# A change to a kernel

A Trainium2 kernel in raw Bass. Each change is traced through the code before it is run; then its result is given, and at the end why.

## The inputs

From the reference program:

~~~python
D_MODEL = 1024
BATCH = 1
SEQ = 512
DEPTH = 2
EPS = 1e-6
D_FF = 4 * D_MODEL
N_EVEN = (DEPTH + 1) // 2
N_ODD = DEPTH // 2
CHUNK = 128
BLOCK_Q = 128
REL_BUCKETS = 32
REL_MAX_DIST = 128
N_BIAS_HEADS = 8
SSD_D_INNER = D_MODEL
SSD_HEAD_DIM = 64
SSD_HEADS = SSD_D_INNER // SSD_HEAD_DIM
SSD_GROUPS = 4
SSD_STATE = 128
SSD_CONV = 4
SSD_CONV_CH = SSD_D_INNER + 2 * SSD_GROUPS * SSD_STATE
DIFF_HEADS = N_BIAS_HEADS
DIFF_HEAD_DIM = D_MODEL // (2 * DIFF_HEADS)
DIFF_QK = DIFF_HEADS * 2 * DIFF_HEAD_DIM
DIFF_V = DIFF_HEADS * 2 * DIFF_HEAD_DIM
EVEN_SPLITS = (SSD_D_INNER, SSD_CONV_CH, SSD_HEADS, DIFF_QK, DIFF_QK, DIFF_V)
EVEN_IN = sum(EVEN_SPLITS)
EVEN_MIX = SSD_D_INNER + DIFF_V
RET_HEADS = 4
RET_QK_DIM = 128
RET_V_DIM = 256
ROPE_BASE = 10000.0
SWA_HEADS = N_BIAS_HEADS
SWA_KV_HEADS = 2
SWA_HEAD_DIM = 64
WINDOW = 128
ODD_IN = sum(ODD_SPLITS)
ODD_MIX = RET_HEADS * RET_V_DIM + SWA_HEADS * SWA_HEAD_DIM
HEAD_DIM = 64
N_GDN = 6
N_NSA = 6
N_NSA_KV = 2
def setup_inputs(seed=0):
    out = dict(first_inputs(seed))
    for name, value in second_inputs(seed + 1).items():
        if name != "x":
            out[name + "_2"] = value
    return out
def setup_inputs(seed=0):
    import zlib
    import numpy as np
    out = dict(_drawn_inputs(seed))
    spreads = {}
    factors = {'e_conv_b': 5.192,
     'e_D': 8.0,
     'o_sinks': 8.0,
     'ln_mix_2': 6.505,
     'gdn_norm_2': 23.199,
     'nsa_pe_k_2': 8.0,
     'nsa_norm_2': 64.0,
     'sb_norm_2': 64.0,
     'ln_ffn_2': 8.0,
     'ln_ple_2': 64.0,
     'ple_norm_2': 184.601,
     'ln_final_2': 170.0,
     'nsa_pe_v_2': 8.0}
    for name, (base, spread) in spreads.items():
        noise = np.random.default_rng([zlib.crc32(name.encode()), seed]).standard_normal(out[name].shape)
        drawn = base * np.exp(spread * noise) if base else spread * noise
        out[name] = jnp.asarray(drawn.astype(out[name].dtype))
    for name, factor in factors.items():
        out[name] = (out[name] * factor).astype(out[name].dtype)
    return out
~~~

## The kernel

This version passes the check below. Parts that the changes do not touch are left out, as marked.

~~~python
from contextlib import ExitStack, contextmanager
import numpy as np
import concourse.bass as bass
from concourse import mybir
P = 128
F32 = mybir.dt.float32
F32R = mybir.dt.float32r
I32 = mybir.dt.int32
ACT = mybir.ActivationFunctionType
ALU = mybir.AluOpType
AX = mybir.AxisListType.X
D = 1024
DT = D // P
S = 512
TC = S // P
EPS = 1e-6
NEG = -1e30
COLS = 512
SLOTS = 2
# ... lines 20 to 37 left out
    for order, (program, begin, length) in enumerate(threads):
        waiting.append([begin, order, begin, length, program(eng)])
    while waiting:
        first = min(waiting, key=lambda thread: thread[:2])
# ... lines 42 to 47 left out
    def __init__(self, begin, length):
        self.begin, self.length = begin, length
        self.programs = {"sync": None, "tensor": None, "vector": None, "scalar": None, "gpsimd": None}
# ... lines 51 to 61 left out
    def __init__(self, k):
        self.k, self.nc = k, k.nc
        self.stack = ExitStack()
        self.held = []
        self.lanes = []
    def __enter__(self):
        return self
    def sbuf(self, name, shape):
        return self.stack.enter_context(self.k.sbuf(name, shape))
    def psum(self, name, shape):
        return self.stack.enter_context(self.k.psum(name, shape))
    def semaphores(self, lane, names):
        made = [self.stack.enter_context(self.nc.semaphore(f"{lane}_{name}")) for name in names.split()]
        self.held += made
        return made
    def lane(self, begin, length):
        self.lanes.append(Lane(begin, length))
        return self.lanes[-1]
# ... lines 80 to 86 left out
                def _(sp):
                    weave(sp, self.threads("sync"))
                @block.tensor
                def _(pe):
                    weave(pe, self.threads("tensor"))
                @block.vector
                def _(dve):
                    weave(dve, self.threads("vector"))
                @block.scalar
                def _(act):
                    weave(act, self.threads("scalar"))
                @block.gpsimd
                def _(pool):
                    weave(pool, self.threads("gpsimd"))
# ... lines 101 to 128 left out
    row, col = i[:, None] % HD, np.arange(HD)[None, :]
# ... lines 130 to 133 left out
    first = (row // 2 == col // 2)
# ... lines 135 to 141 left out
    def __init__(self, nc):
        self.nc = nc
        self.named = {}
        self.at = {}
# ... lines 146 to 148 left out
    def sbuf(self, name, shape, dtype=F32):
        return self.nc.sbuf_tensor(self.unique(name), shape, dtype)
# ... lines 151 to 153 left out
def split_input(k):
    with k.sbuf("h_hi", [P, DT, S]) as k.h_hi, k.sbuf("h_lo", [P, DT, S]) as k.h_lo:
        yield
def bias_window(rows, head, heads, at, width, n=S + P):
# ... lines 158 to 165 left out
    ring = flat[:, 0:8 * D].rearrange("p (u n) -> p u n", u=4)
    x_rows = flat[:, 8 * D:12 * D].rearrange("p (c n) -> p c n", c=TC)
    sq = flat[:, 12 * D:16 * D].rearrange("p (f n) -> p f n", f=DT)
    acc, rstd = scratch[:, 0:2 * D], scratch[:, 3 * D:3 * D + S]
    at = 2 * D
    vec_rows = scratch[:, at:at + 3 * P].rearrange("p (g n) -> p g n", g=3)
    at = 3 * D + S
    tab = scratch[0:REL_BUCKETS, at:at + HEADS + S]
    values, near = scratch[0:HEADS, at + 2 * S:at + 3 * S + P], scratch[0:HEADS, 6 * D:6 * D + BAND + P]
    at = 5 * D + S
# ... lines 176 to 191 left out
        banks = r.psum("opening_banks", [P, 8, S])
# ... lines 193 to 197 left out
        lane = r.lane(0.0, 1.0)
# ... lines 199 to 305 left out
def modulation_lane(k, r, lane, name, a, blocks, ring, acc, time_of, taken):
# ... lines 307 to 311 left out
    def _(sp):
        for n in range(CHUNKS):
            b, c = divmod(n, DT)
            s, part = blocks[b]
# ... lines 316 to 344 left out
        for (s, part), wait in zip(blocks, done):
# ... lines 346 to 352 left out
def shift_lane(k, r, lane, name, gain, shift, rstd, temp, split=True):
    nc = k.nc
    (scaled, hi_done, h_ready) = r.semaphores(name, "scaled hi_done h_ready")
    @lane.scalar
    def _(act):
        for f in range(DT):
            yield 0.8 + 1.4 * f
            act.wait_ge(scaled, f + 1)
            nc.scalar.activation(k.h_hi[:, f, :].bitcast(F32R), temp[:, f, :], ACT.Identity, bias=shift(f)).then_inc(hi_done, 1)
# ... lines 362 to 382 left out
def norm_into(k, gain, shift=None, whole=None):
# ... lines 384 to 391 left out
    ):
        hT = normed if whole is None else whole
# ... lines 394 to 408 left out
        def _(pe):
            for f in range(DT):
                pe.wait_ge(squared, f + 1)
                last = nc.tensor.matmul(stat[:, :], k.at["ones"], hT[:, f, :], start=(f == 0), stop=(f == DT - 1))
            last.then_inc(stat_done, 1)
        @block.vector
        def _(dve):
            dve.wait_ge(rstd_done, 1)
            for f in range(DT):
                nc.vector.scalar_tensor_tensor(hT[:, f, :], k.xT[:, f, :], gain(f), rstd[:, :],
                                               ALU.mult, ALU.mult).then_inc(scaled, 1)
            if whole is None:
                for f in range(DT):
                    dve.wait_ge(hi_done, f + 1)
                    keep_lo(nc, k.h_lo[:, f, :], hT[:, f, :], k.h_hi[:, f, :])
def inverse_root(k, act, out, log, total, scale, log_done, nth=1):
    nc = k.nc
    nc.scalar.activation(log, total, ACT.Ln, bias=k.at["eps"][0:log.shape[0], :], scale=scale).then_inc(log_done, 1)
    act.wait_ge(log_done, nth)
    return nc.scalar.activation(out, log, ACT.Exp, scale=-0.5)
def copy_out(nc, engine, dst, src, scale=None):
    if engine == "act":
        return nc.scalar.activation(dst, src, ACT.Copy, scale=1.0 if scale is None else scale)
# ... lines 432 to 435 left out
CONV = 4
XBC_T = 16
# ... lines 438 to 448 stand in the diff
        inverse_root(k, act, rstd, log_ms, stat, 1.0 / D, log_done).then_inc(rstd_done, 1)
        for f in range(DT):
            yield 0.6 + 0.04 * f
            act.wait_ge(scaled, f + 1)
            if shift is None:
                step = keep_hi(nc, k.h_hi[:, f, :], hT[:, f, :])
            else:
                step = nc.scalar.activation(k.h_hi[:, f, :].bitcast(F32R), hT[:, f, :], ACT.Identity, bias=shift(f))
            step.then_inc(hi_done, 1)
    @lane.tensor
# ... lines 459 to 469 stand in the diff
            yield 0.6 + 0.04 * f
            if f < DT:
                nc.vector.scalar_tensor_tensor(hT[:, f, :], k.xT[:, f, :], gain(f), rstd, ALU.mult, ALU.mult).then_inc(scaled, 1)
            if f:
                dve.wait_ge(hi_done, f)
# ... lines 475 to 479 left out
                step.then_inc(h_ready, 1)
    return h_ready
class Item:
    def __init__(self, kind, load, at, width, out, chunks=(), scale=None, tile=0, func=None, moving=None, ready=(), each=()):
        self.kind, self.load, self.at, self.width, self.out = kind, load, at, width, out
        self.chunks, self.scale, self.tile, self.func, self.moving, self.ready, self.each = chunks, scale, tile, func, moving, ready, each
# ... lines 486 to 492 stand in the diff
    widths = [sum(width for _, width in pieces) for pieces in ranges]
    n_parts = [-(-width // P) for width in widths]
    parts_before = [sum(n_parts[:n]) for n in range(len(ranges) + 1)]
# ... lines 496 to 499 left out
    (landed0, landed1, hi_done, lo_done, item_done, even_freed, odd_freed, tap_done, second_done, third_done, conv_done, silu_done,
     rows_out, feat_out) = r.semaphores(
        "items", "landed0 landed1 hi_done lo_done item_done even_freed odd_freed tap_done second_done third_done conv_done silu_done "
# ... lines 503 to 518 stand in the diff
    def view(m):
        item = items[m]
        if item.kind == "rows":
# ... lines 522 to 529 left out
    def leave(engine, m):
# ... lines 531 to 535 left out
        else:
            step = copy_out(nc, engine, item.out, view(m), item.scale)
        return step.then_inc(freed[m % 2], 1)
# ... lines 539 to 544 stand in the diff
            at = 0
            for col, width in pieces:
                sp.dma_start(ring[:, n % 2, :, at:at + width], views[n][:, :, bass.ds(col, width)]).then_inc(landed[n % 2], 16)
                at += width
    @lane.tensor
    def _(pe):
        for m, item in enumerate(items):
            yield item.begin
            if m >= 2:
                pe.wait_ge(freed[m % 2], m // 2)
# ... lines 555 to 585 left out
    def _(act):
        steps = [(split_time(part), 0, part) for part in range(len(parts))]
        for m, item in enumerate(items):
            end = item.begin + item.length
            if item.kind == "conv":
                steps += [(end, 2, m), (end + 3.0, 3, m)]
            elif owner(m) == "act":
                steps.append((end, 1, m))
        for time, what, n in in_order(steps):
# ... lines 595 to 601 stand in the diff
            elif what == 1:
                act.wait_ge(item_done, n + 1)
                leave("act", n)
            elif what == 2:
                act.wait_ge(item_done, n + 1)
                nc.scalar.activation(items[n].out, banks[:, n % 2, :], ACT.Copy, scale=tap(items[n].tile, 3)).then_inc(tap_done, 1)
            else:
# ... lines 609 to 613 left out
                step.then_inc(silu_done, 1)
    @lane.vector
    def _(dve):
        steps = [(split_time(part) + 0.1, 0, part) for part in range(len(parts))]
        for m, item in enumerate(items):
            end = item.begin + item.length
# ... lines 620 to 643 left out
def ssd_steps_lane(k, r, early, lane, a, decays, rows, tmp, dt_t, stat, dt_ready):
    nc = k.nc
    H = SSD_HEADS
# ... lines 647 to 649 left out
    (rows_in, turn_done, step, neg_a, d_copied, exp_done, log_done, exact_done, dt_done, sum_done, steps_ready) = r.semaphores(
        "steps", "rows_in turn_done step neg_a d_copied exp_done log_done exact_done dt_done sum_done steps_ready")
# ... lines 652 to 656 left out
    def _(sp):
        for i, name in enumerate(("e_dt_bias", "e_A_log", "e_D")):
            sp.dma_start(rows[:, i, :], a[name][0].partition_broadcast(P)).then_inc(rows_in, 16)
        yield 0.0
# ... lines 661 to 717 left out
def scan_lane(k, r, lane, xbc, z, decays, scratch, banks, waits, ROUND):
    nc = k.nc
    H, G, R, N = SSD_HEADS, SSD_G, SSD_HEADS // SSD_G, SSD_HEADS * SSD_P
    dt, dt_a, eacs, to_end, total = (decays[:, i, :] for i in range(5))
    x_rows, x_dt, x_end, y, state = (scratch[:, i * N:(i + 1) * N].rearrange("p (h d) -> p h d", h=H) for i in range(5))
    at = 5 * N
# ... lines 724 to 782 left out
                nc.tensor.matmul(banks[:, 4 + g % 2, :], k.at["after"], steps[:, g % 2, :, :], start=True, stop=True).then_inc(seg_done, 1)
# ... lines 784 to 897 left out
HEADS = 8
# ... lines 899 to 910 left out
    bias = r.sbuf("diff_bias", [P, 2, S])
    neg_max, sums, weight = (r.sbuf(name, [P, DEEP_D, 2]) for name in ("diff_max", "diff_sums", "diff_weight"))
    sq, rstd = r.sbuf("diff_sq", [P, S]), r.sbuf("diff_rstd", [P, S])
    logits, turned, out_ps, stat = banks[:, 0:2, :], banks[:, 2, :], banks[:, 3:5, :], banks[:, 5, :]
    (bias_in0, bias_in1, logit_done, shifted, exp_done, recip_done, lam_done, scaled, mixed, turn_done, turn_out, pv_done, sq_done,
     stat_done, log_done, rstd_done, head_done) = r.semaphores(
# ... lines 917 to 1046 left out
class Block:
    def __init__(self, kind, source, tiles, width=COLS, rows=False, evac=None, moving=None, ready=None, pieces=1, gap=0.0, after=None, conv=None, owner=None):
        self.kind, self.source, self.tiles, self.width, self.rows = kind, source, tiles, width, rows
        self.evac, self.moving, self.ready, self.pieces, self.gap, self.after, self.conv = evac, moving, ready, pieces, gap, after, conv
# ... lines 1051 to 1054 left out
        self.begin, self.owner = 0.0, owner
        self.frees = []
        self.leaves = []
    def part(self, x, q):
        if self.kind == "down":
            return x[:, 0:self.tiles * D].rearrange("p (c n) -> p c n", n=D)[:, :, 2 * P * q:2 * P * (q + 1)]
        return x[:, 0:self.tiles * self.width].rearrange("p (c n) -> p c n", n=self.width)[:, 2 * q:2 * q + 2, :]
    def held(self, x, q):
        if self.kind == "down":
# ... lines 1064 to 1074 stand in the diff
        self.landed = (self.landed0, self.landed1)
        self.n_used = 0
        at = begin
        before = 0
# ... lines 1079 to 1084 left out
        self.end = at
# ... lines 1086 to 1094 left out
        before = self.holder(n, q)
# ... lines 1096 to 1098 left out
def weights_lane(ch, lane):
    k, blocks = ch.k, ch.blocks
    nc = k.nc
    @lane.sync
    def _(sp):
        for n, b in enumerate(blocks):
# ... lines 1105 to 1113 left out
            width = whole.shape[2] // b.pieces
# ... lines 1115 to 1131 left out
    def _(dve):
        for n, b in enumerate(blocks):
            for q in range(b.quarters):
                yield ch.split_time(n, q) + 1.1
                dve.wait_ge(ch.hi_done, b.before + q + 1)
                keep_lo(nc, b.held(ch.w_lo, q), ch.raw(n, q), b.held(ch.w_hi, q)).then_inc(ch.lo_done, 1)
def up_lane(ch, lane, name, numbers, first_set, finish_dst=None, owner=None, hooks={}):
    k, nc, out = ch.k, ch.k.nc, ch.out
    blocks = [ch.blocks[n] for n in numbers]
    conv = [b for b in blocks if b.conv is not None]
    (bank_done, act_freed, dve_freed, tap_done, second_done, silu_done, finished, sums_done, sums_out) = ch.r.semaphores(
        name, "bank_done act_freed dve_freed tap_done second_done silu_done finished sums_done sums_out")
    hook_order = sorted(hooks)
    if conv:
        acc = ch.acc
# ... lines 1147 to 1168 left out
    def _(pe):
        for i, b in enumerate(blocks):
            for q in range(b.quarters):
                hi, lo = b.held(ch.w_hi, q), b.held(ch.w_lo, q)
                for j in range(b.js):
# ... lines 1174 to 1192 left out
                    for e in range(2):
# ... lines 1194 to 1198 left out
                        w_hi, w_lo = hi[:, e, :], lo[:, e, :]
# ... lines 1200 to 1270 left out
    blocks = [ch.blocks[n] for n in numbers]
# ... lines 1272 to 1304 left out
    def _(act):
        for i, b in enumerate(blocks):
            yield slot_time(i)
            for wait in source_ready(i) + slots(i)[2]:
                act.wait_ge(*wait)
            keep_hi(nc, slots(i)[0][:, 0:b.tiles, :], source_of(i)).then_inc(m_hi_done, 1)
    @lane.vector
    def _(dve):
        for i, b in enumerate(blocks):
            yield slot_time(i) + (1.9 if i else 1.8)
            dve.wait_ge(m_hi_done, i + 1)
            keep_lo(nc, slots(i)[1][:, 0:b.tiles, :], source_of(i), slots(i)[0][:, 0:b.tiles, :]).then_inc(m_lo_done, 1)
    return y_done
def residual_lane(ch, lane, name, last, y_done, temp, post=None, partial=None):
    k, nc, out = ch.k, ch.k.nc, ch.out
    T0, group = last.begin + last.length, last.quarter / 2
    (added, pool_added, y0_kept, squared, stat_done, log_done, rstd_done, built) = ch.r.semaphores(
        name, "added pool_added y0_kept squared stat_done log_done rstd_done built")
# ... lines 1323 to 1326 left out
        def _(dve):
            for f in range(DT):
                yield y_end(f) + 0.2
                dve.wait_ge(y_done, f + 1)
                nc.vector.tensor_tensor(k.xT[:, f, :], out[:, f, :], k.xT[:, f, :], ALU.add).then_inc(added, 1)
# ... lines 1332 to 1364 left out
    def _(pool):
        for f in on_pool:
            yield built_time(f) + 0.8
            pool.wait_ge(built, f + 1)
            nc.gpsimd.tensor_tensor(k.xT[:, f, :], k.xT[:, f, :], temp[:, f, :], ALU.add).then_inc(pool_added, 1)
# ... lines 1370 to 1382 left out
    def _(pe):
        for f in range(DT):
            yield y_end(f) + 2.0
            pe.wait_ge(squared, f + 1)
            total = nc.tensor.matmul(out[:, 0, :], k.at["ones"], temp[:, f, :], start=(f == 0), stop=(f == DT - 1))
        total.then_inc(stat_done, 1)
    return ready, [built_time(f) + (2.2 if f in on_pool else 1.9) for f in range(DT)]
def chain_norm_lane(ch, lane, name, added, times, temp, stat, gain, shift=None):
    k, nc = ch.k, ch.k.nc
    T1 = times[-1] + 2.4
    (squared, stat_done, log_done, rstd_done, scaled, hi_done, h_ready) = ch.r.semaphores(
        name, "squared stat_done log_done rstd_done scaled hi_done h_ready")
# ... lines 1395 to 1418 left out
        for _ in range(WARM):
# ... lines 1420 to 1438 left out
def even_mixer(k, a, tiles):
# ... lines 1440 to 1442 left out
    with k.sbuf("lam_cols", [P, 2]) as lam_cols, nc.semaphore("bias_kept") as bias_kept:
# ... lines 1444 to 1450 left out
def even_scan(k, a, xbc, qT, kT, scratch):
    nc = k.nc
    w = a["e_w_in"][0]
    with Region(k) as r:
# ... lines 1455 to 1458 left out
        ring = r.sbuf("ring", [P, SLOTS, DT, P])
        w_hi, w_lo = r.sbuf("w_hi", [P, DT, 4 * P]), r.sbuf("w_lo", [P, DT, 4 * P])
        item_banks, banks = r.psum("item_banks", [P, 2, S]), r.psum("scan_banks", [P, 6, S])
        k_flat = kT.rearrange("p f n -> p (f n)")
        mod_ring, mod_acc = k_flat[:, 0:2 * D].rearrange("p (u n) -> p u n", u=2), k_flat[:, 2 * D:4 * D].rearrange("p (u n) -> p u n", u=2)
        BEGIN, PACE = 7.5, 4.1
        blocks = [(0, 2), (1, 0), (1, 1), (1, 2), (2, 0), (2, 1)]
# ... lines 1466 to 1469 left out
        items = [Item("rows", 2 * t, 0, 2 * P, z[:, c:c + 2, t * 2 * P:(t + 1) * 2 * P], (c, c + 1), func=ACT.Silu)
                 for t in range(4) for c in (0, 2)]
# ... lines 1472 to 1477 left out
        at, placed = BEGIN, []
# ... lines 1479 to 1486 left out
        items = placed
        scan_from = items.index(last_conv) + 1
        h_ready = shift_lane(k, r, r.lane(0.0, 1.0), "input", lambda f: k.pre_gain[:, 0, f:f + 1], lambda f: k.mod[:, f:f + 1],
                             scratch[:, 3 * D:3 * D + S], qT)
        freed, silu_done, _ = items_lane(k, r, r.lane(0.0, 1.0), w, ranges, items, h_ready, ring, w_hi, w_lo, item_banks,
                                         lambda j, i: k.vec[:, 64 + 16 * i + j:64 + 16 * i + j + 1],
                                         bias=lambda j: k.vec[:, P + 96 + j:P + 97 + j], quick=True)
        taken += [left(freed, m) for m, item in enumerate(items) if item.kind == "sums"]
        gains_lane(k, r.lane([item for item in items if item.kind == "sums"][-1].begin + 4.0, 0.0), blocks, taken)
# ... lines 1496 to 1498 left out
        begin = items[scan_from].begin + 3.6
        settle = r.lane(begin - 0.1, 0.0)
        ROUND = 34.0
# ... lines 1502 to 1504 left out
        def _(act):
            nc.scalar.preload_act_table_set(EXP_LN_SET)
            yield 0.0
# ... lines 1508 to 1511 left out
        ring = r.sbuf("ring", [P, SLOTS, DT, P])
        w_hi, w_lo = r.sbuf("w_hi", [P, DT, 4 * P]), r.sbuf("w_lo", [P, DT, 4 * P])
        item_banks, banks = r.psum("item_banks", [P, 2, S]), r.psum("diff_banks", [P, 6, S])
# ... lines 1515 to 1518 left out
        outs = [Item("feat", HEADS + f, 0, P, ssd[:, f, :], each=[(ssd_lo, c + 1) for c in range(DT)] if f == 0 else ()) for f in range(DT)]
        items, at = values + outs, 6.0
# ... lines 1521 to 1525 left out
        freed, _, item_done = items_lane(k, r, r.lane(0.0, 1.0), sources, ranges, items, None, ring, w_hi, w_lo, item_banks, quick=True)
# ... lines 1527 to 1529 left out
        def _(act):
            act.wait_ge(item_done, v_last + 1)
            for f in range(DT):
                yield 1.3 * f
                keep_hi(nc, k.h_hi[:, f, :], ssd[:, f, :]).then_inc(ssd_hi, 1)
        @split.vector
        def _(dve):
            for f in range(DT):
                yield 0.8 + 1.3 * f
                dve.wait_ge(ssd_hi, f + 1)
                keep_lo(nc, k.h_lo[:, f, :], ssd[:, f, :], k.h_hi[:, f, :]).then_inc(ssd_lo, 1)
# ... lines 1541 to 1565 left out
    def _(pe):
        for j in range(2 * RET_H):
            yield STEP_T * j
            if j >= 2:
                pe.wait_ge(cross_done, j - 1)
            nc.tensor.matmul(banks[:, j % 2, :], k.at["swap_128"], qkT[:, j, :], start=True, stop=True).then_inc(swap_done, 1)
    @lane.gpsimd
    def _(pool):
        for j in range(2 * RET_H):
            yield STEP_T * j + 1.0
            pool.wait_ge(swap_done, j + 1)
            nc.gpsimd.tensor_tensor(qkT[:, j, :], qkT[:, j, :], cos, ALU.mult).then_inc(cos_done, 1)
# ... lines 1578 to 1600 left out
    out, sq, rstd = r.sbuf("ret_out", [P, 2, 2 * H, P]), r.sbuf("ret_sq", [P, 2 * H, P]), r.sbuf("ret_rstd", [P, H, P])
# ... lines 1602 to 1749 left out
        first = max(s - 1, 0)
# ... lines 1751 to 1754 left out
    def _(sp):
        yield -1.0
        sp.dma_start(band[:, 0:2, :], bias_window(k.window_rows, 0, 2, 0, BAND, BAND + P)).then_inc(first_in, 16)
        sp.dma_start(sinks[:, :], a["o_sinks"][0].partition_broadcast(P)).then_inc(sinks_in, 16)
        sp.dma_start(band[:, 2:HEADS, :], bias_window(k.window_rows, 2, HEADS - 2, 0, BAND, BAND + P)).then_inc(band_in, 16)
# ... lines 1760 to 1861 left out
    def _(pool):
        yield 0.0
        pool.wait_ge(sinks_in, 16)
        nc.gpsimd.tensor_scalar(neg_sinks[:, :], sinks[:, :], -1.0, None, ALU.mult).then_inc(sinks_turned, 1)
# ... lines 1866 to 1869 left out
        banks = r.psum("odd_banks", [P, 8, S])
        table = r.sbuf("ret_table", [P, 2 * RET_H * P + RET_H])
        table_in, = r.semaphores("odd", "table_in")
        load = r.lane(0.0, 1.0)
        @load.sync
        def _(sp):
            yield 0.0
            sp.dma_start(table[:, :], a["ret_table"][:, 2 * S:]).then_inc(table_in, 16)
# ... lines 1878 to 1880 left out
def up_source(w, cols, width=COLS):
# ... lines 1882 to 1903 left out
def mlp_blocks(k, a, layer, hidden, gap):
    nc = k.nc
    def up(t):
        def dst(j):
            return hidden[:, 4 * t + j, :]
        return Block("up", up_source(a["mlp_w1"][layer], [t * COLS]), DT, evac=relu_of(nc, dst), moving=(k.h_hi, k.h_lo), gap=gap if t == 0 else 0.0,
                     after=lambda j: nc.gpsimd.tensor_tensor(dst(j), dst(j), dst(j), ALU.mult))
    ups = [up(t) for t in range(8)]
    downs, firsts = down_blocks(a["mlp_w2"][layer], MLP_SIZES, 0.5)
    return ups, downs, firsts
MLP_SIZES = (2, 4, 4, 4, 4, 4, 4, 4, 2)
# ... lines 1915 to 1917 left out
    return down_lane(ch, lane, name, [b.number for b in blocks],
                     lambda i: (*halves[i % 2], [blocks[i - 2].frees[3]] if i >= 2 else []),
                     lambda i: tiles[:, 4 * i:4 * i + 4, :], lambda i: [], lambda f: [])
# ... lines 1921 to 1930 left out
def even_tail(k, a, tiles, kv_dup, sv_turned, sv_rows):
    nc = k.nc
    w_in = a["o_w_in"][0]
    temp = tiles[:, DT:2 * DT, :]
# ... lines 1935 to 1945 left out
    with Region(k) as r:
        spare = (r.sbuf("spare_hi", [P, 2, S]), r.sbuf("spare_lo", [P, 2, S]))
        outs, _ = down_blocks(a["e_w_out"][0][D:2 * D], (4, 4))
        ups, downs, firsts = mlp_blocks(k, a, 0, tiles, 19.0)
# ... lines 1950 to 1963 left out
        h_ready = chain_norm_lane(ch, r.lane(0.0, 1.0), "mlp_in", added, times, temp, ch.out[:, 0, :],
# ... lines 1965 to 1974 left out
        mlp_done = hidden_down(ch, r.lane(0.0, 1.0), "mlp_down", k, ups, downs, firsts, tiles, spare, finished)
# ... lines 1976 to 1983 left out
        def _(sp):
            sp.wait_ge(mlp_done, DT)
            sp.dma_start(tiles[:, 24:26, :], a["ret_table"][:, 0:2 * S].rearrange("p (f n) -> p f n", f=2)).then_inc(turns_in, 16)
            sp.wait_ge(turns_in, 16)
            yield 1.0
        @closing.scalar
        def _(act):
            nc.scalar.preload_act_table_set(EXP_LN_SET)
            yield 1.0
# ... lines 1993 to 2000 left out
        def _(dve):
            dve.wait_ge(sv_done, 1)
            nc.vector.tensor_copy(sv_rows, ch.out[:, 3, :].rearrange("p (c n) -> p c n", c=TC))
            yield 1.0
def odd_tail(k, a, tiles):
    with Region(k) as r:
        spare = (r.sbuf("spare_hi", [P, 2, S]), r.sbuf("spare_lo", [P, 2, S]))
        temp = tiles[:, 0:DT, :]
        outs, _ = down_blocks(a["o_w_out"][0], (4, 4, 4))
        ups, downs, firsts = mlp_blocks(k, a, 1, tiles, 19.0)
# ... lines 2011 to 2014 left out
        h_ready = chain_norm_lane(ch, r.lane(0.0, 1.0), "mlp_in", added, times, temp, ch.out[:, 0, :],
                                  lambda f: k.pre_gain[:, 3, f:f + 1], lambda f: k.mod[:, 72 + f:72 + f + 1])
        ups[0].ready = lambda c: [(h_ready, c + 1)]
        finished, *_ = up_lane(ch, r.lane(0.0, 1.0), "mlp_up", [b.number for b in ups], 1)
        mlp_done = hidden_down(ch, r.lane(0.0, 1.0), "mlp_down", k, ups, downs, firsts, tiles, spare, finished)
# ... lines 2020 to 2025 stand in the diff
CMP_LEN, CMP_STRIDE = 32, 16
N_CMP = (S - CMP_LEN) // CMP_STRIDE + 1
V_MIX, V_GCONV, V_FFN, V_PLE, V_PLEN, V_PEK, V_PEV, V_GN, V_NN, V_SN, V_FIN, V_FCONV = 0, 8, 44, 52, 60, 68, 84, 100, 101, 102, 103, 111
W_GDN, W_AB, W_NQ, W_KC, W_KW, W_GATE, W_SQ, W_SV = 0, 1536, 1548, 1932, 2444, 2700, 2718, 3230
def layer_of(ap, l):
    names = " ".join(f"d{i}" for i in range(len(ap.shape) - 1))
    first, *rest = names.split()
    return ap[bass.ds(l, 1)].rearrange(f"a {names} -> (a {first}) {' '.join(rest)}".rstrip())
# ... lines 2034 to 2055 left out
    def _(sp):
        for n, (g, at, count, col, width, src) in enumerate(rows):
            yield BEGIN + 2.0 * n
            sp.dma_start(k.vec_rows[at:at + count, g, col:col + width], src).then_inc(rows_in, 16)
    @lane.tensor
    def _(pe):
        yield BEGIN + 120.0
        pe.wait_ge(rows_in, 16 * len(rows))
# ... lines 2064 to 2077 left out
    def _(dve):
        dve.wait_ge(vec_turned, 1)
        nc.vector.tensor_copy(k.vec2[:, 0:sum(used)], bank[:, 0:sum(used)]).then_inc(vec_out, 1)
        dve.wait_ge(vec_out, 1)
        yield 0.0
    @lane.scalar
    def _(act):
        yield 10.0
        act.wait_ge(vec_out, 1)
# ... lines 2087 to 2108 left out
    def _(pe):
        yield BEGIN + 150.0
        pe.wait_ge(kept, 16)
# ... lines 2112 to 2147 left out
    def _(act):
        yield BEGIN + 52.0
        act.wait_ge(step, 12)
        nc.scalar.activation(table[:, 1, :], ang, ACT.Sin).then_inc(sin_done, 1)
        nc.scalar.activation(table[:, 0, :], turns, ACT.Sin).then_inc(cos_done, 1)
        nc.scalar.preload_act_table_set(EXP_LN_SET)
# ... lines 2154 to 2612 left out
    def _(dve):
        for j, (x, gain, _, _) in enumerate(tiles):
            yield share(j + 1.3)
            dve.wait_ge(rstd_done, j + 1)
            nc.vector.scalar_tensor_tensor(x, x, gain, rstd[:, j % 2, :], ALU.mult, ALU.mult).then_inc(normed, 1)
# ... lines 2618 to 2666 left out
        def _(sp):
            yield 0.0
            sp.wait_ge(pairs_done, 1)
            sp.dma_start(first_part_of(tiles), down_source(layer_of(a["w_out_2"], l), 0, 4)(0)).then_inc(next_in, 16)
        @ahead.tensor
        def _(pe):
            yield 1.0
            pe.wait_ge(next_in, 16)
        gate = r.lane(22.5, 1.0)
        @gate.scalar
        def _(act):
            nc.scalar.activation(gz[:, :, :], gz[:, :, :], ACT.Silu).then_inc(gate_done, 1)
            nc.scalar.preload_act_table_set(EXP_LN_SET)
            yield 0.0
# ... lines 2681 to 2693 left out
    def _(sp):
        sp.dma_start(rows[:, 0, :], layer_of(a["gdn_dt_bias_2"], l).partition_broadcast(P)).then_inc(rows_in, 16)
        sp.dma_start(rows[:, 1, :], layer_of(a["gdn_a_log_2"], l).partition_broadcast(P)).then_inc(rows_in, 16)
        yield 0.0
# ... lines 2698 to 2732 left out
    def _(pe):
        yield 0.5
        pe.wait_ge(step, 4)
        nc.tensor.matmul(sums[:, 0:n], k.at["upto_64"], g, start=True, stop=True)
        nc.tensor.matmul(sums[:, n:2 * n], k.at["after_64"], g, start=True, stop=True).then_inc(sum_done, 1)
# ... lines 2738 to 2774 left out
def delta_lane(k, r, lane, qkv, g, beta, beta_eg, to_end, mixT, scratch, state, banks, steps_ready, normed, silu_done, ROUND):
    nc = k.nc
    H, T, LEVELS = N_GDN, GDN_T, 5
# ... lines 2778 to 3078 left out
def rotary_lane(k, r, lane, tiles, pairs_of, crossed, banks, ready, stat_free):
# ... lines 3080 to 3102 left out
    def _(pool):
        for j in range(n):
            yield (j + 0.1) / steps
            pool.wait_ge(swap_done, j + 1)
            nc.gpsimd.tensor_tensor(tiles[j], tiles[j], k.cos, ALU.mult).then_inc(cos_done, 1)
# ... lines 3108 to 3119 left out
    def _(act):
        for j, (_, dst) in enumerate(pairs_of):
# ... lines 3122 to 3127 stand in the diff
    w = layer_of(a["w_in_2"], l)
    with ExitStack() as ctx:
# ... lines 3130 to 3148 stand in the diff
        items += [Item("conv", 1 + j // 2, j % 2 * P, P, qkv[:, j, :], tile=j) for j in range(3 * GDN_T)]
        items += [Item("feat", 1 + j // 2, j % 2 * P, P, gz[:, j - 3 * GDN_T, :]) for j in range(3 * GDN_T, 4 * GDN_T)]
# ... lines 3151 to 3154 left out
        BEGIN, DELTA, ROUND = 18.0, 94.0, 28.0
# ... lines 3156 to 3159 left out
        with mixing as r:
# ... lines 3161 to 3164 left out
            ring = r.sbuf("ring", [P, SLOTS, DT, 2 * P + 30])
            w_hi, w_lo = r.sbuf("w_hi", [P, DT, 3 * P]), r.sbuf("w_lo", [P, DT, 3 * P])
            item_banks, stat_banks, delta_banks = r.psum("item_banks", [P, 2, S]), r.psum("stat_banks", [P, 2, S]), r.psum("delta_banks", [P, 4, S])
            def scratch(first, count=1):
                width = N_GDN * HD
# ... lines 3170 to 3173 left out
            const_in, = r.semaphores("tables", "const_in")
            @tables.sync
            def _(sp):
                sp.dma_start(const2[:, :], a["const2"]).then_inc(const_in, 16)
                sp.dma_start(table[:, :, :], k.turn_rows).then_inc(const_in, 16)
                yield 0.0
            @tables.tensor
            def _(pe):
                pe.wait_ge(const_in, 32)
                yield 0.0
            @tables.vector
            def _(dve):
                dve.wait_ge(const_in, 32)
                yield 0.0
            @tables.gpsimd
# ... lines 3189 to 3198 stand in the diff
            conv_end = items[12].begin + items[12].length
            normed = key_norm_lane(k, r, r.lane(conv_end + 3.5, 9.0),
                                   [(qkv[:, t, :], HD ** -0.5 if t < GDN_T else 1.0) for t in range(2 * GDN_T)], silu_done,
# ... lines 3202 to 3207 left out
def first_part_of(tiles):
    return tiles[:, 14:16, :].rearrange("p f n -> p (f n)").rearrange("p (c n) -> p c n", c=4)
def layer_tail(k, a, l, tiles):
    nc = k.nc
    K = 2
# ... lines 3213 to 3219 stand in the diff
        (p_in, turn_done, p_hi_done, p_ready, p_step, p_total, p_stat, p_log, p_rstd, p_normed, gate_out) = r.semaphores(
            "ple", "p_in turn_done p_hi_done p_ready p_step p_total p_stat p_log p_rstd p_normed gate_out")
# ... lines 3222 to 3226 left out
        outs, _ = down_blocks(layer_of(a["w_out_2"], l), (4, 4))
        convs = [Block("up", up_source(w_up, [t * 2 * P, FF_T * P + t * 2 * P]), DT, moving=(k.h_hi, k.h_lo), pieces=2, conv=taps(t),
                       gap=0.0 if t else 8.0) for t in range(FF_T // 2)]
        ples = [Block("up", up_source(w_ple, [t * COLS]), K, moving=(p_hi, p_lo), ready=lambda c: [(p_ready, c + 1)],
                      evac=lambda e, j, ps, t=t: copy_out(nc, e, pn[:, 4 * t + j, :], ps)) for t in range(2)]
# ... lines 3232 to 3238 stand in the diff
        y_done = down_lane(ch, r.lane(0.0, 1.0), "mix_out", [b.number for b in outs], lambda i: (*halves[i], []),
                           lambda i: tiles[:, 4 * i:4 * i + 4, :], lambda i: [], lambda f: [(p_ready, f - 5)] if f >= 6 else [])
        added, times = residual_lane(ch, r.lane(0.0, 1.0), "mix_add", outs[-1], y_done, temp)
        h_ready = chain_norm_lane(ch, r.lane(0.0, 1.0), "ffn_in", added, times, temp, ch.out[:, 0, :], lambda f: k.vec2[:, V_FFN + f:V_FFN + f + 1])
        convs[0].ready = lambda c: [(h_ready, c + 1)]
        finished, *_ = up_lane(ch, r.lane(0.0, 1.0), "ffn_up", [b.number for b in ups], 1, lambda t, j: tiles[:, 2 * t + j, :])
        ffn_done = hidden_down(ch, r.lane(0.0, 1.0), "ffn_down", k, ups, downs, firsts, tiles, (p_hi, p_lo), finished, [ples[1].frees[0]])
# ... lines 3246 to 3252 left out
        x_done, = r.semaphores("closing", "x_done")
        @opening.sync
        def _(sp):
            yield ch.blocks[0].begin - 49.5
            sp.dma_start(p_rows, layer_of(a["p_2"], l)[0].rearrange("(c p) n -> p c n", p=P)).then_inc(p_in, 16)
# ... lines 3258 to 3266 left out
        def _(act):
            for f in range(K):
                yield ch.blocks[0].begin + 9.5 + 1.2 * f
                act.wait_ge(turn_done, f + 1)
                keep_hi(nc, p_hi[:, f, :], ch.out[:, 6 + f, :]).then_inc(p_hi_done, 1)
        @opening.vector
        def _(dve):
            for f in range(K):
                yield ch.blocks[0].begin + 10.8 + 1.2 * f
                dve.wait_ge(p_hi_done, f + 1)
                keep_lo(nc, p_lo[:, f, :], ch.out[:, 6 + f, :], p_hi[:, f, :]).then_inc(p_ready, 1)
# ... lines 3278 to 3295 left out
        def _(pe):
            yield stat_time - 1.0
            pe.wait_ge(p_step, 2 * DT - 1)
            pe.wait_ge(*ffn_added[1])
            nc.tensor.matmul(ch.out[:, 1, :], k.at["ones"], ch.y0, start=True, stop=True).then_inc(p_stat, 1)
        @total.scalar
        def _(act):
            yield after_norm
            act.wait_ge(p_stat, 1)
            inverse_root(k, act, ch.y0, ch.y0, ch.out[:, 1, :], 1.0 / D, p_log).then_inc(p_rstd, 1)
# ... lines 3306 to 3314 left out
        def _(dve):
            for f in range(DT):
# ... lines 3317 to 3320 left out
                nc.vector.tensor_tensor(temp[:, f, :], temp[:, f, :], pn[:, f, :], ALU.mult).then_inc(gate_out, 1)
                dve.wait_ge(gate_out, f + 1)
                nc.vector.tensor_tensor(k.xT[:, f, :], k.xT[:, f, :], temp[:, f, :], ALU.add).then_inc(x_done, 1)
        @closing.scalar
        def _(act):
            yield ch.end + 5.0
# ... lines 3327 to 3332 stand in the diff
    nc, r = k.nc, ch.r
    HALF = D // 2
    y_rows = tiles[:, 0:2 * TC, :].rearrange("p f n -> p (f n)").rearrange("p (c n) -> p c n", c=TC)
    gain = tiles[:, 2 * TC:2 * TC + 2, :].rearrange("p f n -> p (f n)")
    parts, total, log, rstd = r.sbuf("out_parts", [P, 2, TC]), r.sbuf("out_sum", [P, TC]), r.sbuf("out_log", [P, TC]), r.sbuf("out_rstd", [P, TC])
    (gain_in, turn_done, squared, sum_done, log_done, rstd_done, out_done, stored) = r.semaphores(
# ... lines 3339 to 3344 left out
    def _(sp):
        yield -40.0
        sp.wait_ge(*hidden_used)
# ... lines 3348 to 3363 left out
    def _(act):
        for h in range(2):
            for c in range(TC):
# ... lines 3367 to 3370 left out
                nc.scalar.activation(by_tile(ch.rstd), turned(c, h), ACT.Square, accum_out=parts[:, h, c:c + 1]).then_inc(squared, 1)
        yield 17.0
        act.wait_ge(sum_done, 1)
        inverse_root(k, act, rstd[:, :], log[:, :], total[:, :], 1.0 / D, log_done).then_inc(rstd_done, 1)
    @lane.vector
    def _(dve):
        yield 16.0
        dve.wait_ge(squared, 2 * TC)
# ... lines 3379 to 3382 left out
        for c in range(TC):
            for h in range(2):
                at = slice(h * HALF, (h + 1) * HALF)
                nc.vector.scalar_tensor_tensor(by_tile(y_rows[:, c, at]), turned(c, h), rstd[:, c:c + 1], by_tile(gain[:, at]), ALU.mult, ALU.mult).then_inc(out_done, 1)
def place(k, buf, arrays):
    at = 0
# ... lines 3389 to 3395 stand in the diff
        k.vec = sb("vec", [P, 2 * P + 1])
        k.c_act = sb("c_act", [P, DT])[:, :]
        k.mod = sb("mod", [P, 96])
# ... lines 3399 to 3413 stand in the diff
def build(nc, a):
    k = Kit(nc)
    with ExitStack() as ctx:
        def sb(name, shape):
            return ctx.enter_context(k.sbuf(name, shape))
        k.const = sb("const_sb", list(a["const"].shape))
# ... lines 3420 to 3428 stand in the diff
       "nsa_pe_v_2", "nsa_cmp_k_w1_2", "nsa_cmp_k_w2_2", "nsa_cmp_v_w1_2", "nsa_cmp_v_w2_2", "nsa_norm_2", "sb_norm_2",
       "w_out_2", "ln_ffn_2", "w_up_2", "ffn_conv_2", "w_down_2", "ln_ple_2", "w_ple_gate_2", "w_ple_2", "ple_norm_2",
# ... lines 3431 to 3449 left out
~~~

## The check

Each version is built for the chip and then run in the instruction-level simulator with its race detector on. The run must end, and the outputs must be finite and agree with the reference within bounds. A version can fail by a data race, a semaphore race, a deadlock, NaN or inf, wrong values, a read of memory that it has not written, or a refusal by the build. The simulator fills memory that was never written with NaN and refuses most reads of bytes that still belong to an earlier tile. The race detector takes semaphore waits and drains, with what follows from them, as order. Queue order serves between TensorE's matmuls and transposes, except in the row-tile case below; on another engine it does not order a compute instruction's write after an earlier compute instruction's read, whatever the distance. It also counts as data races, when nothing orders them, two engines on one PSUM bank and 32-partition quadrant, reads included; two matmuls from different row tiles of one tiling mode into one bank and quadrant; and two Pool instructions in which different Q7 cores both read or both write the same 16 partitions, the cores being counted from each operand's start partition. A wait on an engine's compute instruction covers its earlier compute instructions. Most reads of SBUF or PSUM bytes last written under another tensor's name are refused, padding included.

## Change 1, to the kernel above

~~~diff
--- before.py
+++ after.py
@@ -438,11 +438,11 @@
 E_Z, E_XBC, E_DT, E_Q, E_K, E_V = 0, 1024, 3072, 3088, 4112, 5136
 def norm_lane(k, r, lane, gain, hT, log_ms, rstd, stat, shift=None):
     nc = k.nc
-    (squared, stat_done, log_done, rstd_done, scaled, hi_done, h_ready) = r.semaphores(
-        "input", "squared stat_done log_done rstd_done scaled hi_done h_ready")
+    (squared, odd_squared, stat_done, log_done, rstd_done, scaled, hi_done, h_ready) = r.semaphores(
+        "input", "squared odd_squared stat_done log_done rstd_done scaled hi_done h_ready")
     @lane.scalar
     def _(act):
-        for f in range(DT):
+        for f in range(0, DT, 2):
             nc.scalar.activation(hT[:, f, :], k.xT[:, f, :], ACT.Square).then_inc(squared, 1)
         yield 0.45
         act.wait_ge(stat_done, 1)
@@ -459,11 +459,13 @@
     def _(pe):
         yield 0.1
         for f in range(DT):
-            pe.wait_ge(squared, f + 1)
+            pe.wait_ge((squared, odd_squared)[f % 2], f // 2 + 1)
             last = nc.tensor.matmul(stat, k.at["ones"], hT[:, f, :], start=(f == 0), stop=(f == DT - 1))
         last.then_inc(stat_done, 1)
     @lane.vector
     def _(dve):
+        for f in range(1, DT, 2):
+            nc.vector.tensor_tensor(hT[:, f, :], k.xT[:, f, :], k.xT[:, f, :], ALU.mult).then_inc(odd_squared, 1)
         yield 0.55
         dve.wait_ge(rstd_done, 1)
         for f in range(DT + 1):
@@ -486,7 +488,7 @@
         self.begin, self.length = 0.0, 0.0
 def left(freed, m):
     return freed[m % 2], m // 2 + 1
-def items_lane(k, r, lane, w, ranges, items, h_ready, ring, w_hi, w_lo, banks, tap=None, bias=None, quick=False, first=0.5):
+def items_lane(k, r, lane, w, ranges, items, h_ready, ring, w_hi, w_lo, banks, tap=None, bias=None, quick=False, first=0.5, firsts_at=None, held=None):
     nc = k.nc
     views = [x.rearrange("(k p) n -> p k n", p=P) for x in (w if isinstance(w, list) else [w] * len(ranges))]
     HELD = w_hi.shape[2] // P
@@ -503,16 +505,19 @@
         "rows_out feat_out")
     landed, freed = (landed0, landed1), (even_freed, odd_freed)
     def arrived(n):
-        return 16 * sum(len(pieces) for pieces in ranges[n % 2:n + 1:2])
+        return 16 * sum(len(pieces) for pieces in ranges[n % 2 if held is None else n % 2 or 2:n + 1:2])
     def slot(part):
         n, j = parts[part]
         at = part % HELD * P
         return slice(at, at + min(P, widths[n] - j * P))
     def source(part):
         n, j = parts[part]
-        return ring[:, n % 2, :, j * P:min(j * P + P, widths[n])]
+        load = held if n == 0 and held is not None else ring[:, n % 2, :, :]
+        return load[:, :, j * P:min(j * P + P, widths[n])]
     def split_time(part):
         if part < HELD:
+            if firsts_at is not None:
+                return firsts_at[part]
             return first + part if part < 2 or not quick else first + 3.5 + 2.0 * part
         before = items[users[part - HELD][-1]]
         return before.begin + before.length + 0.3
@@ -539,6 +544,8 @@
     @lane.sync
     def _(sp):
         for n, pieces in enumerate(ranges):
+            if n == 0 and held is not None:
+                continue
             yield 0.0 if n < 2 else split_time(parts_before[n - 1] - 1) + 1.2 if quick else items[users[parts_before[n - 1]][0]].begin
             if n >= 2:
                 sp.wait_ge(lo_done, parts_before[n - 1])
@@ -595,7 +602,8 @@
             yield time
             if what == 0:
                 load, j = parts[n]
-                act.wait_ge(landed[load % 2], arrived(load))
+                if load or held is None:
+                    act.wait_ge(landed[load % 2], arrived(load))
                 if n >= HELD:
                     act.wait_ge(item_done, users[n - HELD][-1] + 1)
                 keep_hi(nc, w_hi[:, :, slot(n)], source(n)).then_inc(hi_done, 1)
@@ -1064,11 +1072,12 @@
             return x[:, QUARTER * q:QUARTER * q + self.tiles * 2 * P].rearrange("p (c n) -> p c n", c=self.tiles)
         return x[:, QUARTER * q:QUARTER * q + 2 * self.width].rearrange("p (c n) -> p c n", c=2)
 class Chain:
-    def __init__(self, k, r, blocks, begin, first_part=None):
+    def __init__(self, k, r, blocks, begin, first_part=None, y0=None):
         self.k, self.r, self.blocks, self.first_part = k, r, blocks, first_part
         self.ring = r.sbuf("ring", [P, SLOTS, 4 * QUARTER])
         self.w_hi, self.w_lo = r.sbuf("w_hi", [P, 4 * QUARTER]), r.sbuf("w_lo", [P, 4 * QUARTER])
-        self.rstd, self.y0 = (r.sbuf(name, [P, S])[:, :] for name in ("rstd", "y0"))
+        self.rstd = r.sbuf("rstd", [P, S])[:, :]
+        self.y0 = r.sbuf("y0", [P, S])[:, :] if y0 is None else y0
         self.out = r.psum("out", [P, 8, S])
         (*self.first, self.landed0, self.landed1, self.hi_done, self.lo_done, self.used) = r.semaphores(
             "w", "first0 first1 first2 first3 landed0 landed1 hi_done lo_done used")
@@ -2020,6 +2029,7 @@
         residual_lane(ch, r.lane(0.0, 1.0), "mlp_post", downs[-1], mlp_done, temp, lambda f: k.post_gain[:, 3, f:f + 1])
         rotary_tables_lane(k, r, r.lane(0.0, 1.0), a, ups[3].begin)
         fetch_vectors_lane(k, r, r.lane(0.0, 1.0), a, 0, downs[2].begin)
+        first_load_lane(k, r, r.lane(ch.end - 2.0, 14.0), a, 0, tiles, (mlp_done, 1))
 N_GDN, N_NSA, N_SB, HD = 6, 6, 4, 64
 GDN_T, NSA_T, SB_T = N_GDN // 2, N_NSA // 2, N_SB // 2
 FF_T = 22
@@ -3122,6 +3132,27 @@
             yield (n + j + 1) / steps
             act.wait_ge(turn_done, j + 1)
             nc.scalar.activation(dst, banks[:, j % 2, :], ACT.Copy).then_inc(turn_out, 1)
+def columns_of(tiles, at, count, width):
+    return tiles[:, at:at + count, :].rearrange("p f n -> p (f n)")[:, 0:width]
+FIRST_LOAD = [(W_KC + 3 * P, P), (W_KW + P, P), (W_AB, 12), (W_GATE, 18)]
+def first_load_of(tiles):
+    width = sum(width for _, width in FIRST_LOAD)
+    return columns_of(tiles, 8, 5, DT * width).rearrange("p (k n) -> p k n", k=DT)
+def first_load_lane(k, r, lane, a, l, tiles, hidden_used):
+    held, w = first_load_of(tiles), layer_of(a["w_in_2"], l).rearrange("(k p) n -> p k n", p=P)
+    load_in, = r.semaphores("first_load", "load_in")
+    @lane.sync
+    def _(sp):
+        yield 0.0
+        sp.wait_ge(*hidden_used)
+        at = 0
+        for col, width in FIRST_LOAD:
+            sp.dma_start(held[:, :, at:at + width], w[:, :, bass.ds(col, width)]).then_inc(load_in, 16)
+            at += width
+    @lane.tensor
+    def _(pe):
+        yield 1.0
+        pe.wait_ge(load_in, 16 * len(FIRST_LOAD))
 def second_mixer(k, a, l, tiles, gain):
     nc = k.nc
     mixT, gz, nq, kv, kv_turned = (tiles[:, at:at + n, :] for at, n in ((0, DT), (8, GDN_T), (11, NSA_T), (14, 4), (18, 4)))
@@ -3130,19 +3161,19 @@
         def sb(name, shape):
             return ctx.enter_context(k.sbuf(name, shape))
         ctx.enter_context(split_input(k))
-        const2 = sb("const2_sb", list(a["const2"].shape))
+        const2 = columns_of(tiles, 22, 5, a["const2"].shape[1])
         place(k, const2, second_constants())
         mixing = Region(k)
-        by_token = sb("by_token", [P, TC, 2 * P + 30])
+        by_token = columns_of(tiles, 29, 3, TC * (2 * P + 30)).rearrange("p (c n) -> p c n", c=TC)
         vs_rows, vw_rows, ab = by_token[:, :, 0:P], by_token[:, :, P:2 * P], by_token[:, :, 2 * P:]
-        sq, sk, sv_rows = sb("sb_q", [P, SB_T, S]), sb("sb_k", [P, SB_T, S]), sb("sb_v", [P, TC, N_SB * HD])
+        sq, sk, sv_rows = sb("sb_q", [P, SB_T, S]), sb("sb_k", [P, SB_T, S]), columns_of(tiles, 27, 2, TC * N_SB * HD).rearrange("p (c n) -> p c n", c=TC)
         cols = sb("gdn_cols", [P, 4, TC * N_GDN])
         gates = sb("nsa_gates", [P, TC, 3 * N_NSA])
         g, beta, beta_eg, to_end = (cols[:, i, :] for i in range(4))
         kc2, vc2, ks2, kw2 = ((kv[:, j, :], kv_turned[:, j, :]) for j in range(4))
         qkv, table = mixing.sbuf("gdn_qkv", [P, 3 * GDN_T, S]), mixing.sbuf("turn_table", [P, 2, S])
         k.cos, k.sin = table[:, 0, :], table[:, 1, :]
-        ranges = [[(W_KC + 3 * P, P), (W_KW + P, P), (W_AB, 12), (W_GATE, 18)]]
+        ranges = [FIRST_LOAD]
         ranges += [[(W_GDN + t * 2 * P, 2 * P)] for t in range(2 * GDN_T)]
         ranges += [[(W_NQ, 2 * P)], [(W_NQ + 2 * P, P), (W_KC, P)], [(W_KC + P, 2 * P)], [(W_KW, P)]]
         items = [Item("rows", 0, 0, 2 * P + 30, by_token[:, c:c + 1, :], (c,)) for c in range(TC)]
@@ -3189,10 +3220,10 @@
             def _(pool):
                 pool.wait_ge(const_in, 32)
                 yield 0.0
-            norm = r.lane(0.0, BEGIN)
+            norm = r.lane(0.0, 2.0)
             turn_vectors_lane(k, r, r.lane(0.0, 1.0), stat_banks[:, 1, :])
             h_ready = norm_lane(k, r, norm, gain, qkv[:, 0:DT, :], kv_turned[:, 0, :], kv_turned[:, 1, :], stat_banks[:, 0, :])
-            freed, silu_done, _ = items_lane(k, r, r.lane(0.0, 1.0), w, ranges, items, h_ready, ring, w_hi, w_lo, item_banks,
+            freed, silu_done, _ = items_lane(k, r, r.lane(0.0, 1.0), w, ranges, items, h_ready, ring, w_hi, w_lo, item_banks, firsts_at=(0.5, 0.94, 0.96), held=first_load_of(tiles), tap=
                                           lambda j, i: k.vec2[:, V_GCONV + 9 * i + j:V_GCONV + 9 * i + j + 1])
             steps_ready = gdn_steps_lane(k, r, r.lane(-1.0, 0.0), r.lane(32.0, 5.0), a, l, ab, g, beta, beta_eg, to_end, gates[:, :, :], step_rows, step_tmp,
                                          stat_banks[:, 1, :], freed)
@@ -3213,7 +3244,7 @@
     w_up, w_down, w_gate, w_ple = (layer_of(a[name], l) for name in ("w_up_2", "w_down_2", "w_ple_gate_2", "w_ple_2"))
     with Region(k) as r:
         r.stack.enter_context(split_input(k))
-        acc, pn = r.sbuf("temp", [P, DT, S]), r.sbuf("ple", [P, DT, S])
+        acc, pn = r.sbuf("temp", [P, DT, S]), tiles[:, FF_T:FF_T + DT, :]
         p_hi, p_lo = r.sbuf("spare_hi", [P, K, S]), r.sbuf("spare_lo", [P, K, S])
         temp = acc[:, :, :]
         p_rows = acc[:, 0:2, :].rearrange("p f n -> p (f n)").rearrange("p (c n) -> p c n", c=TC)
@@ -3232,7 +3263,7 @@
         ups = convs[:3] + ples + convs[3:]
         downs, firsts = down_blocks(w_down, FFN_SIZES, 2.0)
         gates = [Block("up", up_source(w_gate, [t * COLS]), DT, moving=(k.h_hi, k.h_lo), evac=sigmoid(t), gap=0.0 if t else 8.0) for t in range(2)]
-        ch = Chain(k, r, outs + ups + downs + gates, 12.0, first_part_of(tiles))
+        ch = Chain(k, r, outs + ups + downs + gates, 12.0, first_part_of(tiles), tiles[:, 30, :])
         ch.acc = acc[:, :, :].rearrange("p (u j) n -> p u j n", u=2)
         weights_lane(ch, r.lane(0.0, 1.0))
         halves = halves_of(k)
@@ -3327,6 +3358,7 @@
             nc.scalar.preload_act_table_set(EXP_LN_SET)
         if l == 0:
             fetch_vectors_lane(k, r, r.lane(0.0, 1.0), a, 1, downs[1].begin)
+            first_load_lane(k, r, r.lane(gates[1].begin - 20.0, 60.0), a, 1, tiles, (ffn_done, DT))
         else:
             output_lane(k, ch, r.lane(ch.end, 1.0), a, tiles, (ffn_done, DT), x_done)
 def output_lane(k, ch, lane, a, tiles, hidden_used, x_done):
@@ -3389,7 +3421,7 @@
     for name, array in arrays.items():
         k.at[name] = buf[:, at:at + array.shape[1]]
         at += array.shape[1]
-def first_blocks(k, a):
+def first_blocks(k, a, tiles):
     with ExitStack() as ctx:
         def sb(name, shape):
             return ctx.enter_context(k.sbuf(name, shape))
@@ -3399,15 +3431,14 @@
         k.pre_gain = sb("pre_gain", [P, 4, DT])
         k.post_gain = sb("post_gain", [P, 4, DT])
         k.ssd_d = sb("ssd_d", [P, SSD_HEADS])[:, :]
-        tiles = sb("tiles", [P, 32, S])
         even_mixer(k, a, tiles)
         with k.sbuf("sk_dup", [P, 2, S]) as sk_dup, k.sbuf("sv_rows", [P, TC, P]) as sv_rows:
             with k.sbuf("sv_turned", [P, S]) as sv_turned:
                 even_tail(k, a, tiles, sk_dup, sv_turned[:, :], sv_rows[:, :, :])
             odd_mixer(k, a, tiles, sk_dup, sv_rows)
         odd_tail(k, a, tiles)
-def second_blocks(k, a):
-    with k.sbuf("vec2", [P, V_FCONV + 3 * 2 * FF_T]) as k.vec2, k.sbuf("tiles2", [P, FF_T, S]) as tiles:
+def second_blocks(k, a, tiles):
+    with k.sbuf("vec2", [P, V_FCONV + 3 * 2 * FF_T]) as k.vec2:
         for l in range(2):
             second_mixer(k, a, l, tiles, lambda f: k.vec2[:, V_MIX + f:V_MIX + f + 1])
             layer_tail(k, a, l, tiles)
@@ -3420,9 +3451,9 @@
         place(k, k.const, constants())
         k.vec_rows = sb("vec_rows", [P, 3, P])
         k.xT = sb("xT", [P, DT, S])
-        with split_input(k):
-            first_blocks(k, a)
-        second_blocks(k, a)
+        with k.sbuf("tiles", [P, 32, S]) as tiles, split_input(k):
+            first_blocks(k, a, tiles)
+        second_blocks(k, a, tiles)
 INS = ["x", "c", "rel_bias", "norm_gains", "mod_w", "mod_b", "mlp_w1", "mlp_w2", "e_w_in", "e_conv_w", "e_conv_b",
        "e_dt_bias", "e_A_log", "e_D", "e_ssd_norm", "e_lambda", "e_diff_norm", "e_w_out", "o_w_in", "o_sinks", "o_w_out",
        "p_2", "positions_2", "ln_mix_2", "w_in_2", "gdn_conv_2", "gdn_a_log_2", "gdn_dt_bias_2", "gdn_norm_2", "nsa_pe_k_2",
~~~

### Trace

1. Hunks, in order.
 - `norm_lane`: odd squares move to VectorE as `tensor_tensor`; new semaphore `odd_squared`; the PE wait picks between two semaphores.
 - `items_lane`: new arguments `firsts_at` and `held`; `arrived`, `source`, `split_time`, the sync loop and the ACT wait change for load 0.
 - `Chain`: optional `y0`.
 - `odd_tail`: adds `first_load_lane`, waiting on `(mlp_done, 1)`.
 - New helpers `columns_of`, `FIRST_LOAD`, `first_load_of`, `first_load_lane`.
 - `second_mixer`: `const2`, `by_token` and `sv_rows` become views of `tiles`; norm lane length 2.0; the `items_lane` call changes.
 - `layer_tail`: `pn` is tiles 22..29, `y0` is tile 30, and a first load is added for layer 1.
 - `first_blocks`, `second_blocks`, `build`: one `tiles` [P, 32, S], opened in `build`, replaces `tiles` and `tiles2`.

2. Squares. ACT does f=0,2,4,6 and DVE does 1,3,5,7. PE waits f=0 on `squared`>=1, f=1 on `odd_squared`>=1, f=4 on `squared`>=3, f=7 on `odd_squared`>=4. Each semaphore has one incrementing engine. `start` is at f=0 and `stop` at f=7. Later `scalar_tensor_tensor` rewrites hT, after `rstd_done`, which follows `stat_done` and so every square and matmul. The counts agree.

3. Does `arrived` skip the absent load 0 correctly? n=1 gives `ranges[1:2:2]`, 16. n=2 gives `n % 2 or 2` = 2, `ranges[2:3:2]`, 16. n=4 gives `ranges[2:5:2]`, 32. n=3 gives `ranges[1:4:2]`, 32. With `held` None, the start is `n % 2`, as before. The sync loop skips n=0 and ACT omits its wait only for load 0, so increments and waits match.

4. `firsts_at` has three entries. `w_hi` is [P, DT, 3*P], so HELD=3, and load 0 is 128+128+12+18=286 columns, making parts of 128, 128 and 30. Three parts match three entries. The bytes of `held` are 8*286*4=9152 of the 10240 in five tiles. The call ending `tap=` followed by the lambda on the next line is legal inside parentheses.

5. The first load in `odd_tail` writes tiles 8..12. `temp` there is tiles 0..7, so the norm's scratch does not overlap it. `mlp_done`>=1 comes from the down stage's output, whose lines are left out; an accumulated output needs the last hidden block, so the hidden tiles have been split by then. PE waits for `load_in` 64 before the region ends. The layer-0 tail load waits for `(ffn_done, DT)`, stronger still.

6. Do the new views inside `tiles` collide with each other? mixT 0..7, gz 8..10, nq 11..13, kv 14..17, kv_turned 18..21, const2 22..26, sv_rows 27..28, by_token 29..31. `by_token` needs 4*286*4=4576 B of 6144 B; `sv_rows` needs 4*256*4=4096 B of 4096 B. The held load shares 8..12 with gz and nq, but items writing those come after load 0's splits and matmuls, through `hi_done`, `lo_done` and `item_done`. By index the plan is consistent, provided `tiles` is allocated throughout.

7. Is it? The new lines in `build` are:
 `with k.sbuf("tiles", [P, 32, S]) as tiles, split_input(k):`
 `    first_blocks(k, a, tiles)`
 `second_blocks(k, a, tiles)`
 The second call stands outside the `with`. `k.sbuf` returns `self.nc.sbuf_tensor(...)`, a context manager that frees its tensor on exit. So the 64 KiB of `tiles` is released before `second_blocks` allocates anything, while the handle is still used throughout. Formerly `second_blocks` opened its own `tiles2` for its whole body. No printed line holds the new one open.

8. What lands on those bytes? With offsets counted from the old base of `tiles`, and freed space reused from its start: `vec2` is 111+132=243 floats, 972 B, at 0..972. `h_hi` takes 16384 B to 17356; `h_lo` to 33740. `sq` and `sk` have SB_T=2, 4096 B each, to 41932. `cols` 384 B to 42316, `gates` 288 B to 42604. `gdn_qkv` is 9*2048=18432 B, 42604..61036. `turn_table` follows. So `const2`, tile 22 onward, starts at 45056, inside `gdn_qkv`. The held load at 16384..25536 lies under the end of `h_hi` and under `h_lo`. `mixT` lies under `vec2` and `h_hi`. Padding may move these figures slightly, not the overlap of a 64 KiB hole with about 65 KB of new tensors.

9. Are the overlapping accesses ordered? The norm's hT is `qkv[:, 0:DT, :]`. Square f=2 occupies 46700..48748. ACT issues it before its first yield, with no wait printed before it. `sp.dma_start(const2[:, :], a["const2"]).then_inc(const_in, 16)` is issued on sync before any yield as well and writes from 45056 on. The printed waits on `const_in` stand on tensor, vector and the start of gpsimd; none printed is on scalar. Sync does not wait for `squared`. So an ACT write and a DMA write reach the same bytes with nothing between. The Trainium skill's DMA page says the completion semaphore is what shows that the data has landed, and ACT consults none here.

10. What would happen if the order happened to be kind? PE waits for `const_in` 32 and then reads the f=2 square under `gdn_qkv`; if the DMA landed last, that reads bytes written under `tiles`, a refused read. If the square came last, the constants are destroyed. Further on, mixT outputs overwrite `vec2`, and h_lo writes overlap the held load. These are later or depend on schedule.

11. The remaining `layer_tail` moves, `pn` at tiles 22..29 and `y0` at tile 30, do not clash with hidden tiles 0..21 by index, but suffer the same lost allocation: the tail's `h_hi`, `h_lo` and `acc` fall in the same hole.

12. Weighing. Semaphore counts, held load and view indices close. The fault is the released `tiles` used throughout `second_blocks`. Its first printed consequence is the unordered `const2` DMA against the ACT squares at the start of `second_mixer`, met before the PE reads. A refused read of foreign bytes is the nearest alternative, as the same overlap feeds it. The forecast is a data race.

Verdict before the run: it fails with a data race (chance of passing: 4 in 100).

### Result

The version failed with a data race.

~~~text
RaceCondition: Single-core race (core 0)
WRITE(tiles) without proper synchronization with prior op READ(gdn_qkv) which is PE instruction #6968, but this WRITE is only synchronized with PE instructions through #6963. The current op is SDMA packets on HWDGE queue of SP (qSPDynamicHW) engines 0,1,2,3,4,5,6,7,8,9,10,11,12,13,14,15 (#258 on engine 0).
Prior Instruction I-12799 :  PE Matmult wait:S[input_odd_squared]>=1 out=[dt.float32@stat_banks_set:[[1024, 128], [1, 512]]] in=[dt.float32@gdn_qkv_set+512:[[4608, 128], [1, 512]], dt.float32@const_sb_set+128:[[643, 128], [1, 128]]] start_tensor_calc=False stop_tensor_calc=False tile_size=(128, 128) tile_position=(0, 0) 
Current Instruction I-12770 :  SP DMACopy out=[dt.float32@tiles_set+11264:[[16384, 128], [1, 2552]]] in=[dt.float32@in_const2_set:[[2552, 128], [1, 2552]]] queue=qSPDynamicHW mode=Copy oob_is_err=True cce_op=AluOpType.bypass single_packet=False ant_dge_precooked=True  update:S[tables_const_in]+=16
~~~

## Trying a fix

Step 7 found the release of `tiles`, and step 9 the unordered DMA. The message's current write, I-12770 to `tiles` at 11264, is `const2`; its prior read, I-12799, is the f=1 square in `gdn_qkv`. A repair keeps `tiles` allocated through `second_blocks`, with `split_input` closed earlier.

~~~diff
--- before.py
+++ after.py
@@ -3452,7 +3452,8 @@
         k.vec_rows = sb("vec_rows", [P, 3, P])
         k.xT = sb("xT", [P, DT, S])
-        with k.sbuf("tiles", [P, 32, S]) as tiles, split_input(k):
-            first_blocks(k, a, tiles)
-        second_blocks(k, a, tiles)
+        with k.sbuf("tiles", [P, 32, S]) as tiles:
+            with split_input(k):
+                first_blocks(k, a, tiles)
+            second_blocks(k, a, tiles)
 INS = ["x", "c", "rel_bias", "norm_gains", "mod_w", "mod_b", "mlp_w1", "mlp_w2", "e_w_in", "e_conv_w", "e_conv_b",
        "e_dt_bias", "e_A_log", "e_D", "e_ssd_norm", "e_lambda", "e_diff_norm", "e_w_out", "o_w_in", "o_sinks", "o_w_out",
~~~

With `tiles` held, `gdn_qkv` and `const2` no longer share bytes, and `split_input` still ends before the second mixer opens its own. Against `tiles2`, `const2`, `by_token` and `sv_rows`, the mixer takes about 1.6 KB more per partition; the tail takes 2 KB more. Space, or an ordering slip in left-out lines that reuse the tiles, is the remaining risk; the printed indices and counts close, so passing is likely. Chance of passing: 85 in 100.

The patched version passed the check.

The pass confirms the lifetime repair and that the larger space totals fit. The reuse of tiles in left-out lines raised no failure of the check, though the hunks were not tested singly, and the patched version was not run on a chip. The patch cures the fault: separate bytes remove the overlap without an added wait. It gives up no part of the change, and no other printed scope shows the slip.

## Why change 1 failed

The rule comes from the code: `k.sbuf` returns `self.nc.sbuf_tensor(...)`, a context manager, and its bytes may be given to later tensors once the `with` ends, however long the handle is kept. Before the change `second_blocks` opened `tiles2` for its whole body, and `const2` had its own tensor from `sb`, open beside `gdn_qkv`, so the two reported accesses had separate bytes. A chip would likely be harmed (not run): the same addresses serve live tensors, and whichever write lands later destroys the other's bytes.

The trace in hindsight. Step 7 decided it, and steps 8 and 9 carried it to the `const2` DMA. The recounts of steps 3, 4, 6 and 8 hold. Step 9 named the ACT write of f=2; the reported pair is the PE read of f=1, which by step 8's own layout also overlaps `const2`. Step 12's "met before the PE reads" is therefore false: the reported race is the DMA against a PE read.

Step 10 is false: "PE waits for `const_in` 32 and then reads the f=2 square". The message has the f=1 read before that DMA, whose completion the wait needs, and the matmul loop has no yield between f=1 and f=2.

Step 5 rested on left-out down-stage lines; the patched version settles that no failure of the check followed. The overlaps of steps 10 and 11 share the cause and are absent from the patched version.

To carry over. When a buffer handle is passed to a second phase in place of that phase's own allocation, check which `with` or stack owns it and whether that scope still covers every use; then lay the later tensors over any freed bytes.
